# A change to a kernel

A Trainium2 kernel in raw Bass. Each change is traced through the code before it is run; then its result is given, and at the end why.

## The inputs

From the reference program:

~~~python
D_MODEL = 1024
BATCH = 1
SEQ = 256
DEPTH = 2
N_EVEN = (DEPTH + 1) // 2
N_ODD = DEPTH // 2
DIFF_HEADS = 4
DIFF_QK_DIM = 64
DIFF_V_DIM = 2 * DIFF_QK_DIM
ATTN_Q_BLOCK = 128
MOBA_HEADS = 4
MOBA_HEAD_DIM = 128
MOBA_BLOCK = 256
MOBA_TOPK = 3
MOBA_Q_CHUNK = 64
DIFF_QK_W = DIFF_HEADS * 2 * DIFF_QK_DIM
DIFF_V_W = DIFF_HEADS * DIFF_V_DIM
MOBA_W = MOBA_HEADS * MOBA_HEAD_DIM
HY_IN_W = 2 * DIFF_QK_W + DIFF_V_W + 3 * MOBA_W
HY_MIX_W = DIFF_V_W + MOBA_W
GLA_HEADS = 4
GLA_K_W = D_MODEL // 2
GLA_V_W = D_MODEL
GLA_DK = GLA_K_W // GLA_HEADS
GLA_DV = GLA_V_W // GLA_HEADS
GLA_GATE_RANK = 16
GLA_GATE_NORM = 16.0
GLA_CHUNK = 64
GLA_IN_W = 2 * GLA_K_W + 2 * GLA_V_W + GLA_GATE_RANK
D_FF = 4 * D_MODEL
ROPE_THETA = 10000.0
LN_EPS = 1e-5
RMS_EPS = 1e-5
DEEPNORM_ALPHA = (2 * DEPTH) ** 0.25
DEEPNORM_BETA = (8 * DEPTH) ** -0.25
N_MIXERS = 2
N_ATTN_LAYERS = (DEPTH + 1) // 2
N_POOL_LAYERS = DEPTH // 2
GRID_W = 64
EPS = 1e-6
HEAD_DIM = 64
N_KV_HEADS = 4
def setup_inputs(seed=0):
    out = dict(first_inputs(seed))
    for name, value in second_inputs(seed + 1).items():
        if name != "x":
            out[name + "_2"] = value
    return out
def setup_inputs(seed=0):
    import zlib
    import numpy as np
    out = dict(_drawn_inputs(seed))
    spreads = {}
    factors = {'diff_subln': 8.0,
     'gla_b_gate': 8.0,
     'gla_norm': 8.0,
     'attn_norm_2': 3.687,
     'attn_q_gain_2': 8.0,
     'attn_k_gain_2': 7.687,
     'xattn_norm_2': 7.551,
     'mem_norm_2': 5.282,
     'ffn_conv_b_2': 2.941}
    for name, (base, spread) in spreads.items():
        noise = np.random.default_rng([zlib.crc32(name.encode()), seed]).standard_normal(out[name].shape)
        drawn = base * np.exp(spread * noise) if base else spread * noise
        out[name] = jnp.asarray(drawn.astype(out[name].dtype))
    for name, factor in factors.items():
        out[name] = (out[name] * factor).astype(out[name].dtype)
    return out
~~~

## The kernel

This version passes the check below. Parts that the changes do not touch are left out, as marked.

~~~python
from contextlib import ExitStack
import numpy as np
import concourse.bass as bass
from concourse import mybir
from concourse.alu_op_type import AluOpType as ALU
ACT = mybir.ActivationFunctionType
AX = mybir.AxisListType.X
F32 = mybir.dt.float32
F32R = mybir.dt.float32r
BF16 = mybir.dt.bfloat16
U8 = mybir.dt.uint8
P = 128
D = 1024
T = 256
TT = T // P
# ... lines 16 to 22 left out
EPS_RMS2 = 1e-6
LAMBDA_INIT = 0.2
NEG = -3.0e38
SLAB = 2048
RING = 4
LOWS = 6
LOOKAHEAD = 3
TURN = 12
CH = 512
GLA_COLS = 3088
SQ_GROUPS = D_FF // 256
CV_GROUPS = D_FF2 // 256
# ... lines 35 to 52 left out
FF_HH, FF_HL = 7680, 8704
# ... lines 54 to 56 left out
A_ALL = 9728
# ... lines 58 to 60 left out
        self.s0, self.f0, self.r0 = Stage.slabs, Stage.frees, Stage.readies
# ... lines 62 to 69 left out
    st = {}
# ... lines 71 to 95 left out
    for name, stage in st.items():
# ... lines 97 to 116 left out
def build(nc, d):
    st, S = plan()
    out = d["out"]
    with ExitStack() as ctx:
        def sb(name, shape, dt=F32):
            return ctx.enter_context(nc.sbuf_tensor(name, shape, dt))
        def sem(name):
            return ctx.enter_context(nc.semaphore(name))
        wh = sb("wh", [P, RING, SLAB], F32R)
        wl = sb("wl", [P, LOWS, SLAB], F32R)
        raw = nc.alloc_sbuf_tensor_at("raw", [P, LOWS, SLAB], F32, offset=nc.sbuf_base - 4 * LOWS * SLAB)
        xhl = sb("xhl", [P, KT, 2, T], F32R)
        mT = sb("mT", [P, KT, 2, T], F32R)
        X = sb("X", [P, TT, D])
        xn = sb("xn", [P, TT, D])
        arena = sb("arena", [P, A_ALL])
        hh, hl = [nc.alloc_sbuf_tensor_at(name, [P, 2, 2, T], F32R, offset=nc.sbuf_base - 4 * (A_ALL - col)) for name, col in (("hh", FF_HH), ("hl", FF_HL))]
# ... lines 134 to 145 left out
        var = sb("var", [P, TT, 20])
        rstd = sb("rstd", [P, TT, 20])
        rmem = sb("rmem", [P, TT])
        mhalf = sb("mhalf", [P, 20])
# ... lines 150 to 158 left out
        pall = ctx.enter_context(nc.psum_tensor("ps", [P, 8, CH], F32))
        ps = [pall[:, i, :] for i in range(8)]
        xh, xl = xhl[:, :, 0, :], xhl[:, :, 1, :]
# ... lines 162 to 198 left out
        def tr_bank(t, half, base=0, pairs=None):
# ... lines 200 to 202 left out
        def pair(s, n):
            return [v.rearrange("p (k n) -> p k n", n=n) for v in (wh[:, s % RING, :], wl[:, s % LOWS, :])]
        def two(v, s):
            return v.rearrange("p h (n a s) -> p (h n) a s", a=2, s=s)
        raw_loaded = [sem(f"raw_loaded{i}") for i in range(LOWS)]
        wh_ready = sem("wh_ready")
        wl_ready = sem("wl_ready")
        slab_used = sem("slab_used")
        bank_free = sem("bank_free")
        bank_ready = sem("bank_ready")
        tr_done = sem("tr_done")
        xh_done = sem("xh_done")
        x_loaded = [sem(f"x_loaded{t}") for t in range(TT)]
        ident_loaded = sem("ident_loaded")
        half_loaded = [sem(f"half_loaded{s}") for s in range(2)]
        half_hi = sem("half_hi")
        half_lo = sem("half_lo")
# ... lines 220 to 231 left out
        var_ready = sem("var_ready")
        mean_ready = sem("mean_ready")
        rstd_ready = sem("rstd_ready")
        x_ready = sem("x_ready")
# ... lines 236 to 293 left out
        kv_stored = sem("kv_stored")
        kv_loaded = sem("kv_loaded")
        last_values = sem("last_values")
        pool_loaded = sem("pool_loaded")
        pmix_ready = sem("pmix_ready")
        pmix_done = sem("pmix_done")
# ... lines 300 to 305 stand in the diff
        block = ctx.enter_context(nc.Block())
        HY_PAIRS = []
        for t in range(TT):
            HY_PAIRS += [("diff", t, h) for h in range(4)] + [("moba", t, j) for j in range(2)]
        QK_PAIRS = [("gqa", t, j) for t in range(TT) for j in range(4)]
        XA_PAIRS = [("x", t, j) for j in range(2) for t in range(TT)]
        Q_HY, Q_QK = 0, len(HY_PAIRS)
        Q_XA = [Q_QK + len(QK_PAIRS), Q_QK + len(QK_PAIRS) + len(XA_PAIRS)]
        SCALE = {"diff": 64 ** -0.5, "moba": 128 ** -0.5, "gqa": 64 ** -0.5, "x": 256 ** -0.5}
# ... lines 315 to 318 left out
        def key_pairs(kind, j):
            if j < 2:
                return qk[:, 4 + 2 * j:6 + 2 * j, :]
            return xn[:, 1, :].rearrange("p (b t) -> p b t", t=T)[:, 2 * (j - 2):2 * (j - 2) + 2, :]
# ... lines 323 to 343 left out
        @block.sync
        def _(sp):
            def load(s):
                if s >= LOWS:
                    sp.wait_ge(slab_used, s - LOWS + 1)
                sp.dma_start(raw[:, s % LOWS, :], d["w_slabs"][s]).then_inc(raw_loaded[s % LOWS], 16)
# ... lines 350 to 357 stand in the diff
                load(s)
            sp.wait_ge(xn_ready, xn_count("final", 0))
            sp.dma_start(out[0, 0:P, :], xn[:, 0, :]).then_inc(out_done, 16)
            for c in range(2):
                cs = slice(c * CH, (c + 1) * CH)
                sp.wait_ge(out_half, c + 1)
                sp.dma_start(out[0, P:T, cs], xn[:, 1, cs]).then_inc(out_done, 16)
            sp.wait_ge(out_done, 16 * 3)
        @block.gpsimd
        def _(pool):
# ... lines 368 to 374 left out
            def step(ins):
                order[0] += 1
                ins.then_inc(pool_order, 1)
                pool.wait_ge(pool_order, order[0])
            def norm(name, nh, scale, eps, ln=False, col=0):
                for t in range(TT):
                    pool.wait_ge(var_ready, norm_count(name, t))
# ... lines 382 to 384 left out
                    nc.gpsimd.tensor_tensor(dst, dst, mhalf[:, 0:nh], ALU.pow).then_inc(rstd_ready, 1)
            def load_mem(l):
                nc.gpsimd.dma_start(mem[l], d["mem"][0].rearrange("(t p) d -> p t d", p=P)).then_inc(mem_loaded, 16)
            nc.gpsimd.memset(mhalf[:, :], -0.5).then_inc(pool_init, 1)
# ... lines 389 to 394 left out
            pool.wait_ge(raw_loaded[1], 16)
# ... lines 396 to 405 left out
            pool.wait_ge(raw_loaded[5], 16)
# ... lines 407 to 412 left out
            for t in range(TT):
# ... lines 414 to 417 left out
                pool.wait_ge(var_ready, norm_count("hy_heads", t))
                step(nc.gpsimd.tensor_tensor(dst, var[:, t, 0:4], sums, ALU.add))
                nc.gpsimd.tensor_tensor(dst, dst, mhalf[:, 0:4], ALU.pow).then_inc(rstd_ready, 1)
            norm("ln_mix0", 1, 1.0, EPS_LN, ln=True)
            pool.wait_ge(x_ready, x_count("mix0"))
# ... lines 423 to 428 left out
            pool.wait_ge(x_ready, x_count("ffn0"))
# ... lines 430 to 445 left out
            pool.wait_ge(x_ready, x_count("mix1"))
# ... lines 447 to 449 left out
            pool.wait_ge(x_ready, x_count("ffn1"))
# ... lines 451 to 473 left out
            norm("ffn0", 1, 1.0 / D, EPS_RMS2)
            pool.wait_ge(xn_ready, xn_count("ffn0"))
            gain("pool_scale")
            pool.wait_ge(hid_lo, 2 * SQ_GROUPS + CV_GROUPS)
            nc.gpsimd.dma_start(ar(PO_M, TT, 4 * T), d["c_pool"].rearrange("(t p) n -> p t n", p=P)).then_inc(pool_loaded, 16)
            nc.gpsimd.dma_start(ar(PO_W, 8, T), d["pool_w"].rearrange("g (k p) n -> p (g k) n", p=P)).then_inc(pool_loaded, 16)
            norm("pool", 1, 1.0 / D, EPS_RMS2)
            pool.wait_ge(xn_ready, xn_count("pool"))
            gain("xattn_norm1")
            pool.wait_ge(x_ready, x_count("pool"))
            gain("ffn_norm1")
            norm("xattn1", 1, 1.0 / D, EPS_RMS2)
            pool.wait_ge(xn_ready, xn_count("xattn1"))
            gain("final_norm")
            divide_x(1)
            norm("ffn1", 1, 1.0 / D, EPS_RMS2)
            for t in range(TT):
# ... lines 491 to 500 stand in the diff
            def step(ins):
                order[0] += 1
                ins.then_inc(act_order, 1)
                act.wait_ge(act_order, order[0])
            def split(s, i=None, dstep=0):
                if s >= S:
                    return
                act.wait_ge(raw_loaded[s % LOWS], at(i, 16 * dstep // LOWS, 16 * (s // LOWS + 1)))
                if s >= RING:
                    act.wait_ge(slab_used, at(i, dstep, s - RING + 1))
                nc.scalar.activation(wh[:, s % RING, :], raw[:, s % LOWS, :], ACT.Copy).then_inc(wh_ready, 1)
            def prep(name, base=0, ts=range(TT)):
                for t in ts:
                    for half in range(2):
                        act.wait_ge(tr_done, 4 * PREPS.index(name) + 2 * t + half + 1)
                        nc.scalar.activation(xh[:, 4 * half:4 * half + 4, t * P:(t + 1) * P], bank4(tr_bank(t, half, base, name)), ACT.Copy)\
                            .then_inc(xh_done, 1)
            def copy_a(stage, k, dst, base=0, scale=1.0):
                s = stage.s0 + k[1]
                act.wait_ge(bank_ready, stage.r0 + k[0] + 1)
                nc.scalar.activation(dst(0), ps[base + 2 * (k[0] % 2)][:, :], ACT.Copy, scale=scale).then_inc(bank_free, 1)
                act.wait_ge(slab_used, s + 2)
                nc.scalar.activation(dst(1), ps[base + 2 * (k[0] % 2) + 1][:, :], ACT.Copy, scale=scale).then_inc(bank_free, 1)
            def copy_low(stage, j, dst, bank, scale=1.0):
                act.wait_ge(slab_used, stage.s0 + j + 1)
                nc.scalar.activation(dst, halves(bank)[1], ACT.Copy, scale=scale).then_inc(q_low, 1)
            def copy_b(stage, j, dst, scale=1.0, base=0):
                act.wait_ge(slab_used, stage.s0 + j + 1)
                nc.scalar.activation(dst, bank2(base + j % 4), ACT.Copy, scale=scale).then_inc(bank_free, 1)
            def splits(stage, a, b):
                for j in range(a, b):
                    split(stage.s0 + j + LOOKAHEAD)
            def rms_stats(src, w, v, ts=range(TT), junk=xn):
                for t in ts:
                    act.wait_ge(w, v(t))
                    nc.scalar.activation(junk[:, t, :], src[:, t, :], ACT.Square, accum_out=var[:, t, 0:1]).then_inc(var_ready, 1)
# ... lines 537 to 541 left out
            def fill_out(gap, k=0):
                i = FILL_GAPS.index(gap) + k
                l, kind, j = FILLS[i]
                act.wait_ge(slab_used, st["fill" + gap].s0 + k + 1)
# ... lines 546 to 552 left out
            def ln_squares(l):
                for t in range(TT):
                    act.wait_ge(mean_ready, TT * l + t + 1)
                    nc.scalar.activation(ar(SQ_JUNK, TT, D)[:, t, :], X[:, t, :], ACT.Square, bias=nmean[:, t:t + 1], accum_out=var[:, t, 0:1])\
                        .then_inc(var_ready, 1)
# ... lines 558 to 572 left out
            def softmax(pairs, q0, beside=None, before=None):
                def copy_pT(q):
# ... lines 575 to 581 left out
                    nc.scalar.activation(ar(HY_PT, 2, CH)[:, q % 2, 0:w], ps[ring(kind) + q % 2][:, 0:w], ACT.Copy).then_inc(wT_copied, 1)
# ... lines 583 to 600 left out
            def ffn(name, base):
# ... lines 602 to 604 left out
                def group(g, i=None):
                    up = s0 + 2 * g - 1 if g else s0
                    act.wait_ge(slab_used, at(i, TURN, up + 1))
                    nc.scalar.activation(r[:, g % 2].rearrange("p (a t) -> p a t", t=T), halves(2 * (g % 2))[1], ACT.Copy).then_inc(up_low, 1)
                    act.wait_ge(hid_sq, at(i, TURN // 2, base + g + 1))
                    nc.scalar.activation(hh[:, g % 2, :, :].rearrange("p k t -> p (k t)"), h[:, g % 2, :], ACT.Copy).then_inc(hid_hi, 1)
# ... lines 611 to 625 left out
            def conv(name, l, base, cbase):
# ... lines 627 to 630 left out
                def mid(part, dst, ft, e, i):
                    act.wait_ge(bank_free, at(i, 8, stage.f0 + 4 + e + 1))
                    for a in range(2):
                        f = at(i, 8, ft + a)
                        ins = nc.scalar.activation(dst[:, a, :], u[:, part, a, :], ACT.Identity,
                                                   scale=cw[:, l, 1, bass.ds(f, 1)], bias=cw[:, l, 3, bass.ds(f, 1)])
                    ins.then_inc(conv_mid, 1)
                def group(g, i=None):
                    up = s0 + 3 * g - 1 if g else s0
                    act.wait_ge(slab_used, at(i, 12, up + 1))
# ... lines 641 to 647 left out
                    act.wait_ge(slab_used, at(i, 12, up + 2))
# ... lines 649 to 653 left out
                    if g == CV_GROUPS - 1:
                        act.wait_ge(tail_sq, l + 1)
                        nc.scalar.activation(hh[:, g % 2, 0, :], h[:, g % 2, 0:T], ACT.Copy).then_inc(tail_hi, 1)
                        act.wait_ge(hid_sq, base + g + 1)
                        nc.scalar.activation(hh[:, g % 2, 1, :], h[:, g % 2, T:2 * T], ACT.Copy).then_inc(hid_hi, 1)
                    else:
                        act.wait_ge(hid_sq, at(i, 4, base + g + 1))
                        nc.scalar.activation(hh[:, g % 2, :, :].rearrange("p k t -> p (k t)"), h[:, g % 2, :], ACT.Copy).then_inc(hid_hi, 1)
                    if 0 < g < CV_GROUPS - 1:
                        split(up + 2 + LOOKAHEAD, i, 12)
                group(0)
                n = (CV_GROUPS - 1) // 4
# ... lines 666 to 668 left out
                for g in range(1 + 4 * n, CV_GROUPS):
                    group(g)
                splits(stage, 3 * CV_GROUPS - 2, 3 * CV_GROUPS)
            nc.scalar.dma_start(ident, d["c_table"][:, C_IDENT:C_IDENT + P]).then_inc(ident_loaded, 16)
            nc.scalar.dma_start(con[:, C_MASK:C_ROPE_D], d["c_table"][:, C_MASK:C_ROPE_D]).then_inc(con_loaded, 16)
            def half_split(s, h):
                part = slice(h * SLAB // 2, (h + 1) * SLAB // 2)
                act.wait_ge(raw_loaded[s] if h else half_loaded[s], 16)
# ... lines 677 to 684 stand in the diff
            g = st["hy_in"]
            nat = ar(A_NAT, TT, 3072)
            def copy_nat(c):
                copy_a(g, (c, 2 * c), lambda t: nat[:, t, c * CH:(c + 1) * CH],
                       scale={0: SCALE["diff"], 2: SCALE["moba"]}.get(c, 1.0))
            for c in range(5):
# ... lines 691 to 697 left out
            nc.scalar.activation(cw[:, :, :, :].rearrange("p l a j -> p (l a j)"), ps[7][:, 0:16 * FT2], ACT.Copy).then_inc(cw_done, 1)
# ... lines 699 to 703 left out
            def diff_squares(t):
                act.wait_ge(pv_done, Q_HY + 6 * t + 4)
                nc.scalar.activation(ar(HY_SQ, TT, CH)[:, t, :], ps[out_bank("diff", t, 0)][:, :], ACT.Square).then_inc(sq_done, 1)
# ... lines 707 to 724 left out
            act.wait_ge(slab_used, g.s0 + 1)
# ... lines 726 to 758 left out
            for t in range(TT):
                rv = ar(A_NAT, TT, 2048)[:, t, D:2 * D]
                act.wait_ge(bank_free, g.f0 + 4 + 5 + 8)
# ... lines 762 to 819 left out
            def exps_q(k):
# ... lines 821 to 826 left out
                for u in range(4):
                    h = 4 * j + u
                    ins = nc.scalar.activation(ar(QK_P, 2, 4, T)[:, k % 2, u, :], sc[:, u // 2, u % 2, :], ACT.Exp, bias=nb[:, t, h:h + 1],
                                               scale=qsc[:, t, 0, h:h + 1], accum_out=rs[:, t, h:h + 1])
# ... lines 831 to 848 left out
            for l in range(2):
# ... lines 850 to 878 left out
                for h in range(4):
                    act.wait_ge(tr_done, 4 * PREPS.index(f"xo{l}") + h + 1)
                    nc.scalar.activation(xh[:, 2 * h:2 * h + 2, :], bank2(4 + h), ACT.Copy).then_inc(xh_done, 1)
# ... lines 882 to 896 left out
                if l == 0:
                    g = st["kv1"]
                    rms_stats(X, x_ready, x_at("conv0"))
# ... lines 900 to 906 left out
                    rms_stats(X, x_ready, x_at("pool"))
                    nc.scalar.activation(lam[:, 0:1], lam[:, 1:2], ACT.Exp, scale=0.0)
                    splits(g, 3, 4)
                    mem_values(0)
                    splits(g, 4, 5)
                    prep("xq1")
                    splits(g, 5, 6)
                    mem_values(1)
# ... lines 915 to 922 stand in the diff
            def step(ins):
                order[0] += 1
                ins.then_inc(dve_order, 1)
            def sync():
                dve.wait_ge(dve_order, order[0])
            def split(s, i=None, dstep=0):
                if s >= S:
                    return
                dve.wait_ge(wh_ready, at(i, dstep, s + 1))
                nc.vector.tensor_tensor(wl[:, s % LOWS, :], raw[:, s % LOWS, :], wh[:, s % RING, :].bitcast(F32), ALU.subtract)\
                    .then_inc(wl_ready, 1)
            def splits(stage, a, b):
                for j in range(a, b):
                    split(stage.s0 + j + LOOKAHEAD)
            def prep(name, base=0, ts=range(TT)):
                for t in ts:
                    for half in range(2):
                        dve.wait_ge(xh_done, 4 * PREPS.index(name) + 2 * t + half + 1)
                        part = slice(4 * half, 4 * half + 4), slice(t * P, (t + 1) * P)
                        nc.vector.tensor_tensor(xl[:, part[0], part[1]], bank4(tr_bank(t, half, base, name)), xh[:, part[0], part[1]].bitcast(F32),
                                                ALU.subtract).then_inc(bank_free, 1)
            def add_low(k, dst, bank, scale=1.0):
                dve.wait_ge(q_low, k + 1)
                nc.vector.scalar_tensor_tensor(dst, halves(bank)[0], scale, dst, ALU.mult, ALU.add).then_inc(bank_free, 1)
# ... lines 947 to 953 left out
            def mem_apply(l):
                gg = gain(f"mem_norm{l}")
                dve.wait_ge(mem_loaded, 16 * (l + 1))
                for t in range(TT):
                    if l == 0:
                        dve.wait_ge(rstd_ready, norm_count("mem", t))
# ... lines 960 to 967 left out
            def ln_part(c, t, wait_ct, base=0):
                cs = slice(c * CH, (c + 1) * CH)
# ... lines 970 to 973 left out
                if c == 1:
                    sync()
                    nc.vector.bn_aggr(mv[:, t, :], bst[:, t, :, :].rearrange("p c s -> p (c s)")).then_inc(var_ready, 1)
            def ln_center(kind, l, t):
                gg = gain(f"ln_{kind}_g{l}")
                dve.wait_ge(var_ready, norm_count(f"ln_{kind}{l}", t))
                step(nc.vector.scalar_tensor_tensor(X[:, t, :], X[:, t, :], mv[:, t, 0:1], gg, ALU.subtract, ALU.mult))
            def ln_scale(kind, l, t):
                bb = gain(f"ln_{kind}_b{l}")
                sync()
                dve.wait_ge(rstd_ready, norm_count(f"ln_{kind}{l}", t))
                nc.vector.scalar_tensor_tensor(X[:, t, :], X[:, t, :], rstd[:, t, 0:1], bb, ALU.mult, ALU.add).then_inc(x_ready, 1)
# ... lines 986 to 994 left out
            def ln_ffn(l, f):
                w = wait_ffn(st[f"ffn{l}"].s0 + 2 * SQ_GROUPS, f)
                gg, bb = gain(f"ln_ffn_g{l}"), gain(f"ln_ffn_b{l}")
                for t in range(TT):
                    for c in range(2):
                        cs = slice(c * CH, (c + 1) * CH)
                        w(c, t)
                        step(nc.vector.scalar_tensor_tensor(X[:, t, cs], X[:, t, cs], ALPHA, ps[4 + 2 * c + t][:, :], ALU.mult, ALU.add,
                                                            accum_out=lnsum[:, t, c:c + 1]))
# ... lines 1004 to 1009 left out
                    dve.wait_ge(rstd_ready, norm_count(f"ln_ffn{l}", t))
                    nc.vector.scalar_tensor_tensor(X[:, t, :], xn[:, t, :], rstd[:, t, 0:1], bb, ALU.mult, ALU.add).then_inc(x_ready, 1)
            def wait_a(stage):
                def w(c, t):
                    if t == 0:
                        dve.wait_ge(bank_ready, stage.r0 + c + 1)
                    else:
                        dve.wait_ge(slab_used, stage.s0 + 2 * c + 2)
# ... lines 1018 to 1032 left out
            def residual(c, t, wait_ct, base=0):
                cs = slice(c * CH, (c + 1) * CH)
                wait_ct(c, t)
                ins = nc.vector.tensor_tensor(X[:, t, cs], ps[base + 2 * c + t][:, :], X[:, t, cs], ALU.add)
                if c == 1:
                    ins.then_inc(x_ready, 1)
# ... lines 1039 to 1145 left out
            def conv(name, l, base, cbase, lbase):
# ... lines 1147 to 1150 left out
                def sums(part, e, i):
                    dve.wait_ge(up_low, at(i, 8, lbase + e + 1))
                    nc.vector.tensor_tensor(u[:, part], halves(2 * part)[0], u[:, part], ALU.add).then_inc(bank_free, 1)
# ... lines 1154 to 1164 left out
                def last_half(a, g):
# ... lines 1166 to 1171 left out
                    else:
                        ins.then_inc(conv_tap, 1)
                        dve.wait_ge(tail_hi, l + 1)
                        nc.vector.tensor_tensor(hl[:, g % 2, 0, :], h[:, g % 2, 0:T], hh[:, g % 2, 0, :].bitcast(F32), ALU.subtract).then_inc(tail_lo, 1)
# ... lines 1176 to 1185 left out
                def last_group():
# ... lines 1187 to 1193 left out
                    dve.wait_ge(gate_act, CV_GROUPS * l + g + 1)
# ... lines 1195 to 1197 left out
                    nc.vector.tensor_tensor(hl[:, g % 2, 1, :], h[:, g % 2, T:2 * T], hh[:, g % 2, 1, :].bitcast(F32), ALU.subtract).then_inc(hid_lo, 1)
                    split(up + 1 + LOOKAHEAD)
                def group(g, i=None):
# ... lines 1201 to 1206 left out
                    dve.wait_ge(gate_act, at(i, 4, CV_GROUPS * l + g + 1))
# ... lines 1208 to 1211 left out
                    nc.vector.tensor_tensor(hl[:, g % 2, :, :].rearrange("p k t -> p (k t)"), h[:, g % 2, :],
                                            hh[:, g % 2, :, :].rearrange("p k t -> p (k t)").bitcast(F32), ALU.subtract).then_inc(hid_lo, 1)
# ... lines 1214 to 1216 left out
                n = (CV_GROUPS - 1) // 4
# ... lines 1218 to 1220 left out
                for g in range(1 + 4 * n, CV_GROUPS - 1):
                    group(g)
                last_group()
                splits(stage, 3 * CV_GROUPS - 2, 3 * CV_GROUPS - 1)
            def half_split(s, h):
                part = slice(h * SLAB // 2, (h + 1) * SLAB // 2)
                dve.wait_ge(wh_ready if h else half_hi, s + 1)
# ... lines 1228 to 1235 stand in the diff
            nat = ar(A_NAT, TT, 3072)
            splits(g, 0, 4)
            dve.wait_ge(small_loaded, 16 * 6)
            step(nc.vector.tensor_copy(lvmask[:, :], arena[:, HY_SQ:HY_SQ + 8 * P]))
            pairs4 = lam_in[:, :, :].rearrange("p (a b) w -> p a b w", b=2)
            step(nc.vector.tensor_tensor(pairs4[:, :, 0, :], pairs4[:, :, 0, :], pairs4[:, :, 1, :], ALU.mult))
            sync()
            nc.vector.tensor_reduce(lam[:, 2:4], pairs4[:, :, 0, :], AX, ALU.add).then_inc(lam_sum, 1)
# ... lines 1244 to 1260 left out
            dve.wait_ge(bank_free, g.f0 + 4 + 4)
            for t in range(TT):
                rope(nat[:, t, 0:1024], xn[:, 0, :], 16, 32, rope_d[0][:, t, :], rope_d[1][:, t, :]).then_inc(rope_done, 1)
# ... lines 1264 to 1266 left out
            dve.wait_ge(bank_free, g.f0 + 4 + 8)
            for t in range(TT):
                rope(nat[:, t, 1024:2048], xn[:, 0, :], 8, 64, rope_m[0][:, t, :], rope_m[1][:, t, :]).then_inc(rope_done, 1)
# ... lines 1270 to 1285 left out
            def diff_sums(t):
                dve.wait_ge(sq_done, t + 1)
                nc.vector.tensor_reduce(var[:, t, 0:4], ar(HY_SQ, TT, CH)[:, t, :].rearrange("p (h w) -> p h w", w=P), AX, ALU.add)\
                    .then_inc(var_ready, 1)
            def diff_out(t):
                dve.wait_ge(rstd_ready, norm_count("hy_heads", t))
# ... lines 1292 to 1324 left out
            for t in range(TT):
                dve.wait_ge(ln_done, t + 1)
                nc.vector.scalar_tensor_tensor(gg[:, t, :], ps[4 + t][:, :], 0.0, gTmp[:, t, :], ALU.min, ALU.subtract).then_inc(g_ready, 1)
# ... lines 1328 to 1491 left out
            for l in range(2):
# ... lines 1493 to 1506 left out
                def copy_x(k):
# ... lines 1508 to 1510 left out
                    nc.vector.tensor_copy(ar(XA_PT, 2, CH)[:, k % 2, :], ps[2 + k % 2][:, :]).then_inc(x_copied, 1)
                def low_x(h):
                    dve.wait_ge(xh_done, 4 * PREPS.index(f"xo{l}") + h + 1)
                    rows = slice(2 * h, 2 * h + 2)
                    nc.vector.tensor_tensor(xl[:, rows, :], bank2(4 + h), xh[:, rows, :].bitcast(F32), ALU.subtract).then_inc(bank_free, 1)
# ... lines 1516 to 1537 left out
                if l == 0:
                    residual_rms(st["xo0"], "ffn0", "ffn_norm0")
                    prep("conv0")
                    splits(st["xo0"], 3, 4)
                else:
                    w = wait_x(st["xo1"])
                    residual(0, 0, w), residual(1, 0, w)
                    rms_apply("ffn1", "ffn_norm1", ts=(0,))
                    splits(st["xo1"], 1, 2)
                    residual(0, 1, w)
                    splits(st["xo1"], 2, 3)
                    prep("conv1", base=4, ts=(0,))
                    residual(1, 1, w)
                    rms_apply("ffn1", "ffn_norm1", ts=(1,))
                    prep("conv1", base=4, ts=(1,))
                    splits(st["xo1"], 3, 4)
                if l == 0:
                    splits(st["fillH"], 0, 1)
# ... lines 1556 to 1570 stand in the diff
                    splits(g, 0, 2)
                    gs = gain("pool_scale")
                    for t in range(TT):
                        for c in range(2):
                            cs = slice(c * CH, (c + 1) * CH)
                            dve.wait_ge(py_ready, 2 * t + c + 1)
                            step(nc.vector.tensor_tensor(xn[:, t, cs], ps[2 * t + c][:, :], gs[:, cs], ALU.mult))
                            sync()
                            ins = nc.vector.tensor_tensor(X[:, t, cs], X[:, t, cs], xn[:, t, cs], ALU.add)
                        ins.then_inc(x_ready, 1)
# ... lines 1581 to 1587 left out
            dve.wait_ge(rstd_ready, norm_count("final"))
            for c in range(2):
                cs = slice(c * CH, (c + 1) * CH)
                nc.vector.scalar_tensor_tensor(xn[:, 1, cs], X[:, 1, cs], rstd[:, 1, 0:1], gg[:, cs], ALU.mult, ALU.mult).then_inc(out_half, 1)
        @block.tensor
        def _(pe):
            def slab(s, i=None, step=0):
                pe.wait_ge(wl_ready, at(i, step, s + 1))
            def prep(src, w, v, base=0, warm=0, ts=range(TT), pairs=None):
                for t in ts:
                    if t and warm:
                        stay_warm(warm, 4)
                    pe.wait_ge(w, v(t))
                    for half in range(2):
                        for k in range(4):
                            c = (4 * half + k) * P
                            ins = nc.tensor.transpose(ps[tr_bank(t, half, base, pairs)][:, k * P:(k + 1) * P], src[:, t, c:c + P], ident)
                        ins.then_inc(tr_done, 1)
# ... lines 1606 to 1621 stand in the diff
                        if free is None and c == 0:
                            pe.wait_ge(bank_free, stage.f0 + (4 if half else 2 * t + 1))
                        o = ps[base + 2 * (c % 2) + t][:, :]
                        ts = slice(t * P, (t + 1) * P)
                        for k in ks:
                            kt = 4 * half + k
                            nc.tensor.matmul(o, x[0][:, kt, ts], wa[:, k, :], start=(kt == 0), stop=False)
                            nc.tensor.matmul(o, x[0][:, kt, ts], wb[:, k, :], start=False, stop=False)
                            ins = nc.tensor.matmul(o, x[1][:, kt, ts], wa[:, k, :], start=False, stop=(kt == KT - 1))
                        if half == 1 and t == 0 and 3 in ks:
                            ins.then_inc(bank_ready, 1)
                    ins.then_inc(slab_used, 1)
                    if between:
                        between(half)
            def project_heads(stage, in_first, in_last=None):
                for t in range(TT):
                    ts = slice(t * P, (t + 1) * P)
                    for half in range(2):
                        for c in range(2):
# ... lines 1641 to 1644 left out
                            wa, wb = pair(s, CH)
                            o = ps[2 * c + t][:, :]
                            for k in range(4):
                                kt = 4 * half + k
                                if t == 0 and c == 0 and k % 2 == 0:
                                    pe.wait_ge(bank_free, stage.f0 + kt // 2 + 1)
# ... lines 1651 to 1653 left out
                            if t:
                                ins.then_inc(slab_used, 1)
# ... lines 1656 to 1659 left out
            def project_out(stage, src, w, v, between=None, first=True):
                if first:
                    prep(src, w, v, ts=(0,))
                for t in range(TT):
                    ts = slice(t * P, (t + 1) * P)
                    for c in range(2):
                        for half in range(2):
# ... lines 1667 to 1672 left out
                            if c == 0:
                                pe.wait_ge(bank_free, stage.f0 + 2 * t + half + 1)
                            wa, wb = pair(s, CH)
# ... lines 1676 to 1681 left out
                            if t == 1:
                                ins.then_inc(slab_used, 1)
# ... lines 1684 to 1693 left out
            def keys(s, bank, mid=None):
                slab(s)
                wa, wb = pair(s, T)
                for a in range(2):
                    if a and mid:
                        mid()
                    o, cs = bank2(bank)[:, a, :], slice(a * P, (a + 1) * P)
# ... lines 1701 to 1704 left out
                ins.then_inc(slab_used, 1)
            def fill(gap, k=0, mid=None):
# ... lines 1707 to 1714 left out
                wa, wb = pair(s, T)
# ... lines 1716 to 1723 left out
                ins.then_inc(slab_used, 1)
            def slab_up(s, bank, tiles=(0, 1), i=None, step=0, stage=None):
                slab(s, i, step)
                wa, wb = pair(s, T)
                if stage:
                    pe.wait_ge(bank_free, stage.f0 + 2)
                for a in tiles:
                    o = bank2(bank)[:, a, :]
                    cs = slice(a * P, (a + 1) * P)
                    for kt in range(KT):
                        if stage and a == tiles[0] and kt % 4 == 0:
                            pe.wait_ge(xh_done, 4 * stage.prep + 3 + kt // 4)
                        nc.tensor.matmul(o, wa[:, kt, cs], xh[:, kt, :], start=(kt == 0), stop=False)
                        nc.tensor.matmul(o, wb[:, kt, cs], xh[:, kt, :], start=False, stop=False)
                    for kt in range(KT):
                        if stage and a == tiles[0] and kt % 4 == 0:
                            pe.wait_ge(bank_free, stage.f0 + 3 + kt // 4)
                        ins = nc.tensor.matmul(o, wa[:, kt, cs], xl[:, kt, :], start=False, stop=(kt == KT - 1))
                ins.then_inc(slab_used, 1)
            def slab_wide(s, bank, i=None, step=0, stage=None):
                slab(s, i, step)
                wa, wb = pair(s, T)
                if stage:
                    pe.wait_ge(bank_free, stage.f0 + 2)
                for a in range(2):
                    if stage and a:
                        pe.wait_ge(bank_free, stage.f0 + 3)
                    for kt in range(KT):
                        if stage and a == 0 and kt % 4 == 0:
                            pe.wait_ge(xh_done, 4 * stage.prep + 3 + kt // 4)
                        nc.tensor.matmul(ps[bank + a][:, 0:T], wb[:, kt, a * P:(a + 1) * P], xh[:, kt, :], start=(kt == 0), stop=False,
                                         skip_group_check=True)
                for a in range(2):
                    for kt in range(KT):
                        if stage and a == 0 and kt % 4 == 0:
                            pe.wait_ge(bank_free, stage.f0 + 3 + kt // 4)
                        ins = nc.tensor.matmul(ps[bank + a], wa[:, kt, a * P:(a + 1) * P], xhl[:, kt, :, :], start=False, stop=(kt == KT - 1),
                                               skip_group_check=True)
                ins.then_inc(slab_used, 1)
            def open_down(*banks):
                for b in banks:
                    nc.tensor.matmul(ps[b][:, :], zero_bf[:, 0:P], zero_bf[:, :], start=True, stop=False, skip_group_check=True)
            def down_part(s, par, t, c, last=False, ks=range(2)):
                wa, wb = pair(s, D)
                o = ps[4 + 2 * c + t][:, :]
                ts, cs = slice(t * P, (t + 1) * P), slice(c * CH, (c + 1) * CH)
                for k in ks:
                    nc.tensor.matmul(o, hh[:, par, k, ts], wa[:, k, cs], start=False, stop=False, skip_group_check=True)
# ... lines 1772 to 1782 stand in the diff
                s0 = stage.s0
                def up(g, i=None):
                    if g:
                        pe.wait_ge(bank_free, at(i, TURN // 2, stage.f0 + g + 3))
                    slab_wide(s0 + 2 * g - 1 if g else s0, 2 * (g % 2), i=i, step=TURN, stage=None if g else stage)
                def down(g, i=None):
                    pe.wait_ge(hid_lo, at(i, TURN // 2, base + g + 1))
                    slab_down(s0 + 2 * g + 2, g % 2, i, TURN)
# ... lines 1791 to 1809 left out
                slab(s + 1)
                for c in range(2):
                    ins = down_part(s + 1, (g + 1) % 2, 0, c, last=True)
                ins.then_inc(ff_first, 1)
                down_part(s, g % 2, 1, 1).then_inc(slab_used, 1)
                for c in range(2):
                    ins = down_part(s + 1, (g + 1) % 2, 1, c, last=True)
                ins.then_inc(slab_used, 1)
            def conv(name, base):
                stage = st[name]
                s0 = stage.s0
                def up(g, i=None):
                    s = s0 + 3 * g - 1 if g else s0
                    for a in range(2):
                        pe.wait_ge(bank_free, at(i, 8, stage.f0 + 2 * g + a + 3 if g else stage.f0 + 2 + 2 * a))
# ... lines 1825 to 1831 stand in the diff
                    slab(s)
                    for c in range(2):
                        down_part(s, par, 0, c, ks=(0,))
                    pe.wait_ge(hid_lo, base + CV_GROUPS)
                    for c in range(2):
                        ins = down_part(s, par, 0, c, True, ks=(1,))
                    ins.then_inc(ff_first, 1)
# ... lines 1839 to 1845 stand in the diff
                def tile_high(e, a, t):
                    wa = pair(s0 + e, T)[0]
                    ts = slice(t * P, (t + 1) * P)
                    for kt in range(KT):
                        ins = nc.tensor.matmul(bank2(2 * e + a)[:, :, ts], wa[:, kt, a * P:(a + 1) * P], xhl[:, kt, :, ts], start=False,
                                               stop=t == 1 and kt == KT - 1, skip_group_check=True)
                    return ins
                def tile_low(e, t):
                    wb = pair(s0 + e, T)[1]
                    ts = slice(t * P, (t + 1) * P)
                    for a in range(2):
                        for kt in range(KT):
                            nc.tensor.matmul(bank2(2 * e + a)[:, 0, ts], wb[:, kt, a * P:(a + 1) * P], xh[:, kt, ts], start=False, stop=False,
                                             skip_group_check=True)
                def up_by_token():
                    open_up(0, 2)
                    pe.wait_ge(wh_ready, s0 + 2)
                    pe.wait_ge(bank_free, stage.f0 + 2)
                    tile_high(0, 0, 0)
                    tile_high(1, 0, 0)
                    pe.wait_ge(x_ready, x_count("xo1"))
# ... lines 1867 to 1874 left out
                    pe.wait_ge(xh_done, 4 * stage.prep + 4)
                    for e in range(2):
                        tile_low(e, 1)
                        pe.wait_ge(bank_free, stage.f0 + 4)
                        for a in range(2):
                            ins = tile_high(e, a, 1)
                        ins.then_inc(slab_used, 1)
# ... lines 1882 to 1916 left out
            def scores(q, bank, kind, t, j):
                w = width(kind, t)
                if kind == "x":
                    pe.wait_ge(bank_free, st[f"xq{int(q >= Q_XA[1])}"].f0 + 4 + 2 * (j + 1))
# ... lines 1921 to 1987 left out
            def values_q(k, v):
                _, t, j = QK_PAIRS[k]
                pe.wait_ge(q_copied, k + 2)
                if t:
                    pe.wait_ge(bank_free, st["wo"].f0 + 1 + j // 2)
# ... lines 1993 to 1999 left out
            def attention(pairs, q0, v, started=0, before_last=None):
# ... lines 2001 to 2003 left out
                for k, pair in enumerate(pairs):
# ... lines 2005 to 2009 left out
                    probs_T(q0 + k, *pair)
                    if k:
                        values(q0 + k - 1, *pairs[k - 1], v)
                values(q0 + len(pairs) - 1, *pairs[-1], v)
            def x_at(name):
                return lambda t: x_count(name, t)
            def xn_at(name):
                return lambda t: xn_count(name, t)
# ... lines 2018 to 2027 stand in the diff
            pe.wait_ge(cw_loaded, 16 * 8)
            for l in range(2):
                for a in range(4):
                    c = (4 * l + a) * 2 * FT2
                    ins = nc.tensor.transpose(ps[7][:, c:c + 2 * FT2], cw_rows[:, l, a, :], con[0:2 * FT2, C_IDENT:C_IDENT + 2 * FT2])
# ... lines 2033 to 2038 left out
            def first_scores(half):
                if half == 0:
                    hy_blocks(range(4, 8))
                    pe.wait_ge(bank_free, st["hy_in"].f0 + 4 + 10)
# ... lines 2043 to 2046 left out
            pe.wait_ge(bank_free, st["hy_in"].f0 + 4 + 12)
# ... lines 2048 to 2060 left out
            pe.wait_ge(bank_free, g.f0 + 5)
            pe.wait_ge(fill_done, 2)
            for t in range(TT):
                nc.tensor.matmul(ps[4 + t][:, :], hlow[:, t * P:(t + 1) * P], wup, start=True, stop=True).then_inc(z_ready, 1)
            slab_wide(g.s0 + 2, 2)
            pe.wait_ge(bank_free, g.f0 + 6)
# ... lines 2067 to 2072 left out
            pe.wait_ge(bank_free, g.f0 + 7)
            slab_wide(g.s0 + 4, 2)
            def level(lv):
# ... lines 2076 to 2078 left out
                if lv == 0:
                    pe.wait_ge(bank_free, g.f0 + 9)
# ... lines 2081 to 2096 left out
            pe.wait_ge(bank_free, g.f0 + 8)
# ... lines 2098 to 2102 left out
            pe.wait_ge(bank_free, g.f0 + 4 + 5 + 8)
# ... lines 2104 to 2389 left out
~~~

## The check

Each version is built for the chip and then run in the instruction-level simulator with its race detector on. The run must end, and the outputs must be finite and agree with the reference within bounds. A version can fail by a data race, a semaphore race, a deadlock, NaN or inf, wrong values, a read of memory that it has not written, or a refusal by the build. The simulator fills memory that was never written with NaN and refuses most reads of bytes that still belong to an earlier tile.

## Change 1, to the kernel above

~~~diff
--- before.py
+++ after.py
@@ -300,6 +300,9 @@
         py_ready = sem("py_ready")
         last_down = sem("last_down")
         last_half = sem("last_half")
+        last_quarter = sem("last_quarter")
+        quarter_sum = sem("quarter_sum")
+        tail_var = sem("tail_var")
         out_half = sem("out_half")
         out_done = sem("out_done")
         kv = nc.dram_tensor("kv", (4, P, CH), F32, kind="Internal").ap()
@@ -350,8 +353,8 @@
             H = SLAB // 2
             sp.dma_start(X[:, 0, :], d["x"][0, 0:P, :]).then_inc(x_loaded[0], 16)
             sp.dma_start(raw[:, 0, 0:H], d["w_slabs"][0, :, 0:H]).then_inc(half_loaded[0], 16)
+            sp.dma_start(raw[:, 0, H:SLAB], d["w_slabs"][0, :, H:SLAB]).then_inc(raw_loaded[0], 16)
             sp.dma_start(X[:, 1, :], d["x"][0, P:T, :]).then_inc(x_loaded[1], 16)
-            sp.dma_start(raw[:, 0, H:SLAB], d["w_slabs"][0, :, H:SLAB]).then_inc(raw_loaded[0], 16)
             sp.dma_start(raw[:, 1, 0:H], d["w_slabs"][1, :, 0:H]).then_inc(half_loaded[1], 16)
             sp.dma_start(raw[:, 1, H:SLAB], d["w_slabs"][1, :, H:SLAB]).then_inc(raw_loaded[1], 16)
             for s in range(2, S):
@@ -491,10 +494,13 @@
                 dst = rstd[:, t, 0:1]
                 pool.wait_ge(var_ready, norm_count("final", t))
                 if t:
-                    step(nc.gpsimd.tensor_scalar(dst, var[:, t, 0:1], var[:, t, 1:2], EPS_RMS2, ALU.add, ALU.add))
+                    step(nc.gpsimd.tensor_tensor(dst, var[:, t, 2:3], var[:, t, 3:4], ALU.add))
+                    nc.gpsimd.tensor_tensor(dst, dst, mhalf[:, 0:1], ALU.pow).then_inc(rstd_ready, 1)
                 else:
                     step(nc.gpsimd.tensor_scalar(dst, var[:, t, 0:1], 1.0 / D, EPS_RMS2, ALU.mult, ALU.add))
-                nc.gpsimd.tensor_tensor(dst, dst, mhalf[:, 0:1], ALU.pow).then_inc(rstd_ready, 1)
+                    nc.gpsimd.tensor_tensor(dst, dst, mhalf[:, 0:1], ALU.pow).then_inc(rstd_ready, 1)
+                    pool.wait_ge(tail_var, 1)
+                    step(nc.gpsimd.tensor_scalar(var[:, 1, 3:4], var[:, 1, 0:1], var[:, 1, 1:2], EPS_RMS2, ALU.add, ALU.add))
         @block.scalar
         def _(act):
             order = [0]
@@ -677,8 +683,8 @@
                 nc.scalar.activation(wh[:, s, part], raw[:, s, part], ACT.Copy).then_inc(wh_ready if h else half_hi, 1)
             prep("hy_in", ts=(0,))
             half_split(0, 0)
-            prep("hy_in", ts=(1,))
             half_split(0, 1)
+            prep("hy_in", base=4, ts=(1,))
             half_split(1, 0), half_split(1, 1)
             split(2)
             nc.scalar.dma_start(con[:, C_ROPE_D:C_ALL], d["c_table"][:, C_ROPE_D:C_ALL]).then_inc(rope_loaded, 16)
@@ -915,8 +921,10 @@
             rms_stats(X, x_ready, x_at("conv1"), (0,))
             act.wait_ge(last_half, 1)
             nc.scalar.activation(xn[:, 1, 0:CH], X[:, 1, 0:CH], ACT.Square, scale=D ** -0.5, accum_out=var[:, 1, 0:1])
+            act.wait_ge(quarter_sum, 1)
+            nc.scalar.activation(xn[:, 1, CH:CH + T], X[:, 1, CH:CH + T], ACT.Square, scale=D ** -0.5, accum_out=var[:, 1, 1:2]).then_inc(tail_var, 1)
             act.wait_ge(x_ready, x_count("conv1"))
-            nc.scalar.activation(xn[:, 1, CH:D], X[:, 1, CH:D], ACT.Square, scale=D ** -0.5, accum_out=var[:, 1, 1:2]).then_inc(var_ready, 1)
+            nc.scalar.activation(xn[:, 1, CH + T:D], X[:, 1, CH + T:D], ACT.Square, scale=D ** -0.5, accum_out=var[:, 1, 2:3]).then_inc(var_ready, 1)
         @block.vector
         def _(dve):
             order = [0]
@@ -1228,8 +1236,8 @@
                 nc.vector.tensor_tensor(wl[:, s, part], raw[:, s, part], wh[:, s, part].bitcast(F32), ALU.subtract).then_inc(wl_ready if h else half_lo, 1)
             prep("hy_in", ts=(0,))
             half_split(0, 0)
-            prep("hy_in", ts=(1,))
             half_split(0, 1)
+            prep("hy_in", base=4, ts=(1,))
             half_split(1, 0), half_split(1, 1)
             split(2)
             g = st["hy_in"]
@@ -1556,15 +1564,22 @@
                     dve.wait_ge(cw_done, 1)
                 conv(f"conv{l}", l, 2 * SQ_GROUPS + CV_GROUPS * l, 2 * CV_GROUPS * l, 2 * SQ_GROUPS + 2 * CV_GROUPS * l)
                 w = wait_ffn(st[f"conv{l}"].s0 + 3 * CV_GROUPS, 2 + l)
+                if l:
+                    dve.wait_ge(slab_used, st["conv1"].s0 + 3 * CV_GROUPS - 1)
+                    step(nc.vector.tensor_tensor(X[:, 1, CH:D], ps[7][:, :], X[:, 1, CH:D], ALU.add))
                 residual(0, 0, w, 4), residual(1, 0, w, 4)
-                if l == 0:
-                    splits(st["conv0"], 3 * CV_GROUPS - 1, 3 * CV_GROUPS)
                 if l:
                     dve.wait_ge(last_down, 1)
                     nc.vector.tensor_tensor(X[:, 1, 0:CH], ps[5][:, :], X[:, 1, 0:CH], ALU.add).then_inc(last_half, 1)
+                    sync()
+                    dve.wait_ge(last_quarter, 1)
+                    nc.vector.tensor_tensor(X[:, 1, CH:CH + T], ps[2][:, 0:T], X[:, 1, CH:CH + T], ALU.add).then_inc(quarter_sum, 1)
+                    dve.wait_ge(last_quarter, 2)
+                    nc.vector.tensor_tensor(X[:, 1, CH + T:D], ps[3][:, 0:T], X[:, 1, CH + T:D], ALU.add).then_inc(x_ready, 1)
                 else:
+                    splits(st["conv0"], 3 * CV_GROUPS - 1, 3 * CV_GROUPS)
                     residual(0, 1, w, 4)
-                residual(1, 1, w, 4)
+                    residual(1, 1, w, 4)
                 if l == 0:
                     g = st["kv1"]
                     rms_apply("pool", "pool_norm")
@@ -1606,16 +1621,48 @@
             def stay_warm(n, bank):
                 for _ in range(n):
                     nc.tensor.matmul(ps[bank][:, :], zero_bf[:, 0:P], zero_bf[:, :], start=True, stop=True)
+            def first_slab():
+                f0 = st["hy_in"].f0
+                wa, wb = pair(0, CH)
+                o = ps[0][:, :]
+                for h in range(2):
+                    ks = range(2 * h, 2 * h + 2)
+                    pe.wait_ge(wh_ready if h else half_hi, 1)
+                    if h == 0:
+                        pe.wait_ge(bank_free, f0 + 1)
+                    for k in ks:
+                        nc.tensor.matmul(o, xh[:, k, 0:P], wa[:, k, :], start=(k == 0), stop=False)
+                        nc.tensor.matmul(o, xl[:, k, 0:P], wa[:, k, :], start=False, stop=False)
+                        if k == 2:
+                            prep(X, x_loaded[1], lambda t: 16, base=4, ts=(1,))
+                    if h:
+                        slab(0)
+                    else:
+                        pe.wait_ge(half_lo, 1)
+                    for k in ks:
+                        nc.tensor.matmul(o, xh[:, k, 0:P], wb[:, k, :], start=False, stop=False)
+                o = ps[1][:, :]
+                pe.wait_ge(xh_done, 3)
+                for k in range(4):
+                    nc.tensor.matmul(o, xh[:, k, P:T], wa[:, k, :], start=(k == 0), stop=False)
+                    nc.tensor.matmul(o, xh[:, k, P:T], wb[:, k, :], start=False, stop=False)
+                pe.wait_ge(bank_free, f0 + 3)
+                for k in range(4):
+                    ins = nc.tensor.matmul(o, xl[:, k, P:T], wa[:, k, :], start=False, stop=False)
+                ins.then_inc(slab_used, 1)
             def chunk_a(stage, c, j, free=None, base=0, between=None, x=(xh, xl)):
                 for half in range(2):
                     s = stage.s0 + j + half
-                    if s < 2:
+                    if s == 0:
+                        first_slab()
+                        continue
+                    if s == 1:
                         pe.wait_ge(half_lo, s + 1)
                     else:
                         slab(s)
                     wa, wb = pair(s, CH)
-                    for t, ks in ((0, (0, 1)), (1, (0, 1)), (0, (2, 3)), (1, (2, 3))) if s < 2 else [(t, range(4)) for t in range(TT)]:
-                        if s < 2 and (t, ks[0]) == (0, 2):
+                    for t, ks in ((0, (0, 1)), (1, (0, 1)), (0, (2, 3)), (1, (2, 3))) if s == 1 else [(t, range(4)) for t in range(TT)]:
+                        if s == 1 and (t, ks[0]) == (0, 2):
                             slab(s)
                         if half == 0:
                             pe.wait_ge(bank_free, (stage.f0 if free is None else free) + 2 * c + t + 1)
@@ -1772,11 +1819,11 @@
                     nc.tensor.matmul(o, hh[:, par, k, ts], wb[:, k, cs], start=False, stop=False, skip_group_check=True)
                     ins = nc.tensor.matmul(o, hl[:, par, k, ts], wa[:, k, cs], start=False, stop=last and k == 1, skip_group_check=True)
                 return ins
-            def slab_down(s, par, i=None, step=0):
+            def slab_down(s, par, i=None, step=0, close=False):
                 slab(s, i, step)
                 for t in range(TT):
                     for c in range(2):
-                        ins = down_part(s, par, t, c)
+                        ins = down_part(s, par, t, c, close and (t, c) == (1, 1))
                 ins.then_inc(slab_used, 1)
             def ffn(name, base, fills):
                 stage = st[name]
@@ -1825,7 +1872,7 @@
                         slab_wide(s + a, 2 * a, i=i, step=12, stage=None if g or a else stage)
                 def down(g, i=None):
                     pe.wait_ge(hid_lo, at(i, 4, base + g + 1))
-                    slab_down(s0 + 3 * g + 4, g % 2, i, 12)
+                    slab_down(s0 + 3 * g + 4, g % 2, i, 12, name == "conv1" and g == CV_GROUPS - 2)
                 def last_down_slab():
                     s, par = s0 + 3 * CV_GROUPS - 1, (CV_GROUPS - 1) % 2
                     pe.wait_ge(tail_lo, int(name == "conv1") + 1)
@@ -1839,7 +1886,18 @@
                     ins = down_part(s, par, 1, 0, True)
                     if name == "conv1":
                         ins.then_inc(last_down, 1)
-                    down_part(s, par, 1, 1, True).then_inc(slab_used, 1)
+                    if name == "conv0":
+                        down_part(s, par, 1, 1, True).then_inc(slab_used, 1)
+                        return
+                    wa, wb = pair(s, D)
+                    pe.wait_ge(bank_free, stage.f0 + 4 + 2 * CV_GROUPS)
+                    for q in range(2):
+                        o, cs = ps[2 + q][:, 0:T], slice(CH + q * T, CH + (q + 1) * T)
+                        for k in range(2):
+                            nc.tensor.matmul(o, hh[:, par, k, P:T], wa[:, k, cs], start=(k == 0), stop=False)
+                            nc.tensor.matmul(o, hh[:, par, k, P:T], wb[:, k, cs], start=False, stop=False)
+                            ins = nc.tensor.matmul(o, hl[:, par, k, P:T], wa[:, k, cs], start=False, stop=(k == 1))
+                        ins.then_inc(last_quarter, 1)
                 def open_up(*banks):
                     for b in banks:
                         nc.tensor.matmul(ps[b][:, :], zero_bf[:, 0:P], zero_bf[:, :], start=True, stop=False, skip_group_check=True)
@@ -2018,10 +2076,8 @@
             pe.wait_ge(pool_init, 2)
             stay_warm(7, 4)
             pe.wait_ge(ident_loaded, 16)
-            for t in range(TT):
-                prep(X, x_loaded[t], lambda t: 16, ts=(t,))
-                if t == 0:
-                    stay_warm(6, 4)
+            prep(X, x_loaded[0], lambda t: 16, ts=(0,))
+            stay_warm(6, 4)
             for c in range(5):
                 chunk_a(st["hy_in"], c, 2 * c, between=(lambda half: mem_prep(0) if half == 0 else None) if c == 4 else None)
             pe.wait_ge(mem_lo, 4)
~~~

### Trace

1. The diff, hunk by hunk.
 - Semaphores `last_quarter`, `quarter_sum`, `tail_var` are added.
 - SP: the load of the second half of `raw[:, 0]` moves ahead of the load of `X[:, 1]`.
 - Pool, final norm: `var[:, 1, 3:4]` is formed early after `tail_var`; the last step adds columns 2 and 3.
 - ACT and DVE at the start: `half_split(0, 1)` moves before `prep` of tile 1, which takes `base=4`.
 - ACT at the end: the second square splits into two of 256 columns, on `quarter_sum` and on `x_ready`.
 - DVE at the end: bank 7 is added early to `X[:, 1, CH:D]`, then banks 2 and 3; the conv0 `splits` move into the else branch.
 - PE: `first_slab` serves slab 0 and `chunk_a` keeps the halved path for s == 1; `slab_down` gains `close`; the last part of conv1 goes to banks 2 and 3; tile 1's `prep` moves into `first_slab`.

2. Start-up on ACT, DVE and PE, by counts, with hy_in as the first stage. PE transposes tile 0 (`tr_done` 1, 2). ACT copies it (`xh_done` 1, 2), then makes `half_hi` 1 and `wh_ready` 1. DVE subtracts (`bank_free` 1, 2), then gives `half_lo` 1 and `wl_ready` 1. None of these needs tile 1. Could PE deadlock, since tile 1 is transposed only inside `first_slab`? Before that point PE waits `half_hi` 1, `bank_free` 1, `half_lo` 1 and `wh_ready` 1, all reachable. After k = 2 comes `prep(X, x_loaded[1], ...)`, giving `tr_done` 3, 4, which ACT awaits after `half_split(0, 1)`. Then `slab(0)` needs `wl_ready` 1, which DVE gives before its own tile-1 `prep`. The moves on ACT and DVE remove the cycle that the old order would have formed. The SP order follows the same demand and each load keeps its own semaphore. No deadlock.

3. Products in `first_slab`. Bank 0 for tile 0: h = 0 gives xh·wa and xl·wa for k = 0, 1, then xh·wb; h = 1 does k = 2, 3. `start` falls only on k = 0. All four k lie in the first half of KT, so `bank_free` f0+1 covers xl and `xh_done` 1 behind it. The wb halves are covered by `half_lo` 1 and `wl_ready` 1. Bank 1 for tile 1: xh·wa and xh·wb after `xh_done` 3, xl·wa after `bank_free` f0+3. Three products per k for both tiles, nothing stopped, since half 1 continues in the same banks. `slab_used` rises once, as slab 0 requires. The `continue` skips `between`, which is None for c = 0.

4. Is bank 1 written before its old content is read? If the second half of tile 0 was transposed into bank 1 (`tr_bank` is left out), ACT's read is before `xh_done` 2 and DVE's before `bank_free` 2. PE waits only `xh_done` 3 explicitly before `start=True` on `ps[1]`. However `slab(0)` waited `wl_ready` 1, whose increment belongs to a DVE instruction issued after both subtractions of tile 0. The Trainium skill's PSUM page says VectorE and ScalarE queues are strict FIFO; it does not word completion order as such. The kernel already depends on this: ACT's `Square` into `var[:, 1, 0:1]` carries no increment and is covered by the next one. DVE itself could issue `half_split(0, 1)` only behind both subtractions, so `bank_free` 2 stands behind `wl_ready` 1. Closed.

5. Tile 1's transposes with base 4. PE, ACT and DVE all use `base=4, ts=(1,)`. PE passes `pairs=None` while ACT passes the name; the removed calls had that same difference for hy_in. The banks come from base 4, which conv1 uses for both tiles, so the index stays in range. Does anything else occupy those banks? `stay_warm(6, 4)` writes bank 4 from PE itself, earlier in its own order, with no reader. `chunk_a` uses banks 0 to 3. The `ps[7]` transposes of cw come after slab 1, which waits `bank_free` f0+4, so the tile-1 subtraction is over. The interleaved transposes hit another bank than the open group in bank 0. Closed.

6. Slab 1 path. `half_lo` 2 is waited, then `bank_free` f0+4 for c == 0, `slab(s)` at `(0, 2)`. `bank_ready` rises at t = 0 with 3 in ks, and `slab_used` becomes 2. For c = 1, banks 2 and 3 wait f0+3 and f0+4, both true. Unchanged otherwise.

7. Early read of bank 7. Slab numbering: up(g) uses s0+3g-1 and s0+3g, down(g) uses s0+3g+4-... as written, `s0 + 3 * g + 4`. For g = CV_GROUPS-2 that is s0+3·CV_GROUPS-2. DVE waits `slab_used` s0+3·CV_GROUPS-1, exactly its completion. `down_part` for t = 1, c = 1 writes bank 4+2+1 = 7. Does PE touch bank 7 later? The last slab writes 4 and 6, then 5, then banks 2 and 3; conv1 no longer calls `down_part(s, par, 1, 1, True)`. `close` sets `stop` on the final k = 1 product of (1, 1). It needs a Python g equal to CV_GROUPS-2; PE's loop lines are left out, but DVE and ACT unroll the tail with literal g. DVE reads bank 7 while PE writes other banks. Can DVE block PE here? Every split of conv1's slabs and every `hid_lo` is issued before. Closed.

8. Banks 2 and 3. The last up group left its second part there. Per stage, `prep` frees four times and `sums` twice per group; up(g) waits f0+2g+a+3, which agrees with 4+2(g-1)+a+1. All groups give f0+4+2·CV_GROUPS, the value PE waits. ACT's low-half read precedes DVE's, through `up_low`. The two groups go to distinct banks, each with start at k = 0 and stop at the last product, 256 columns wide. The slice `CH + q*T` ends at 1024. `hid_lo` and `slab(s)` were awaited earlier in `last_down_slab`. DVE reads bank 2 after `last_quarter` 1 while PE writes bank 3: different banks.

9. X on DVE. `step` on `X[:, 1, CH:D]` is followed by `sync()` before the quarter adds, so the read-after-write that the VectorE page warns of is waited. Quarter 0 raises `quarter_sum`, quarter 1 raises `x_ready`, once for tile 1, as `residual(1, 1)` did. The missing last `slab_used` of conv1: were its waiters kept? `residual(.., 1, w, 4)` now stands under else, so w is called for t = 0 only, and SP's `load` waits at most S-LOWS. The conv0 `splits` keep their position between the tile-0 and tile-1 residuals. Nothing starves.

10. The statistics. ACT reads `X[:, 1, CH:CH+T]` after `quarter_sum` while DVE writes CH+T on: disjoint. Each square writes its own part of `xn[:, 1]` and its own column 0, 1 or 2. Pool awaits `tail_var`, writes column 3 = v0 + v1 + eps through `step`, then adds column 2 after `var_ready`. The three sums carry 1/D and eps enters once. Column 3 is written before its read and lies within 20. `rstd_ready` still rises once per tile, and `tail_var` does not depend on Pool. The operands keep the form of the removed `tensor_scalar`, in SBUF.

11. Weighing. No fault was met. The riskiest new access is PE's `start=True` on `ps[1]` in `first_slab` without its own bank wait; `slab(0)` closes it, being signalled from DVE behind both tile-0 subtractions. The second is the early read of bank 7, closed by the `slab_used` count of down(CV_GROUPS-2). What remains open lies in left-out `tr_bank`, `wait_ffn` and the PE loop of conv. The forecast is that the version passes.

Verdict before the run: it passes the check (chance of passing: 85 in 100).

### Result

The version passed the check. It also gave the right result on a Trainium2 chip.

## Why change 1 passed

A near version failed with a data race:

~~~text
PsumBankConflict: PSUM bank conflict (core 0): PE WRITE(ps) and the earlier DVE READ(ps) both use PSUM bank 1, partitions 0-31, and nothing orders them: the earlier instruction is DVE instruction #5 and engine PE is only synchronized with DVE instructions through #4.
Prior Instruction I-2736 : DVE TensorTensor wait:S[xh_done]>=3 out=[dt.float32r@xhl_set+384:[[4096, 128], [512, 4], [1, 128]]] in=[dt.float32@ps_set+512:[[4096, 128], [1, 512]], dt.float32@xhl_set+128:[[4096, 128], [512, 4], [1, 128]]] op=AluOpType.subtract  update:S[bank_free]++1
[cut]
~~~

From that version to this one:

~~~diff
--- before.py
+++ after.py
@@ -685,5 +685,5 @@
             half_split(0, 0)
             half_split(0, 1)
-            prep("hy_in", ts=(1,))
+            prep("hy_in", base=4, ts=(1,))
             half_split(1, 0), half_split(1, 1)
             split(2)
@@ -1238,5 +1238,5 @@
             half_split(0, 0)
             half_split(0, 1)
-            prep("hy_in", ts=(1,))
+            prep("hy_in", base=4, ts=(1,))
             half_split(1, 0), half_split(1, 1)
             split(2)
@@ -1635,5 +1635,5 @@
                         nc.tensor.matmul(o, xl[:, k, 0:P], wa[:, k, :], start=False, stop=False)
                         if k == 2:
-                            prep(X, x_loaded[1], lambda t: 16, ts=(1,))
+                            prep(X, x_loaded[1], lambda t: 16, base=4, ts=(1,))
                     if h:
                         slab(0)
~~~

The most fragile place is the first write to `ps[1]` in `first_slab`. Before it PE executes `pe.wait_ge(xh_done, 3)`, which reports only ACT's copy of the first half of tile 1. DVE's subtraction of that half is reported by `bank_free`, and `pe.wait_ge(bank_free, f0 + 3)` comes after eight matmuls into `ps[1]`.

That is safe only if tile 1's transposes are not in bank 1. The line that ensures it is `prep(X, x_loaded[1], lambda t: 16, base=4, ts=(1,))`, with `base=4` on the ACT and DVE side as well. `tr_bank` is left out, so the bank it gives is likely in 4 to 7.

The near version omits `base=4` in these three lines. Its message names the DVE reader: input `ps_set+512` is bank 1, and output `xhl_set+384` is `xl`, tile 1, half 0. It is DVE instruction #5, after two tile-0 subtractions and two half splits. PE is synchronized through #4, the one behind `slab(0)`. The PE write is not named in full, but PE reaches #4 only at `slab(0)` and #5 at `pe.wait_ge(bank_free, f0 + 3)`, and its only writes to bank 1 between the two are the eight `ps[1]` matmuls. The older `chunk_a` waited `2 * t + 1`, f0+3 for tile 1, before its first write.

The deciding rule is the message's: two engines on one PSUM bank and quadrant need an order. The Trainium skill's PSUM page says the same.

The trace in hindsight. The pass was reached with an incomplete cause. Step 11 found the riskiest write, `ps[1]`, but its "`slab(0)` closes it" is false: that wait covers DVE through #4 (message), while the near version's reader of bank 1 is #5, the subtraction of tile 1's first half. `base=4` closes it. Step 4 guessed tile 0's second half in bank 1, as an if, on the left-out `tr_bank`; it did not test tile 1's half. Step 5 recorded `base=4` as consistent without seeing that it is what keeps the read by tile 1's subtraction out of bank 1. Step 7 rested on the left-out PE loop of conv, step 9 on left-out `wait_ffn`. The result settles these for the simulator and the chip run.

To carry over. When a change writes a PSUM bank after waiting for only one of the engines that read it, check whether the other reader, here DVE's subtraction behind `bank_free`, uses the same bank or another.
